# Two-layer decoder with adaptive modulation, mixed token mixers and squared-ReLU feed-forward

A Trainium2 kernel in Tile, and a series of changes to it. Each change is traced through the code, then its result is given.

The kernel runs two decoder layers over 512 tokens of width 1024, held as four 128-row tiles, with large matmuls done as three products of high and low parts. In layer 0, `first_projection` walks the hand-written list `START`, whose steps load tiles, compute row statistics, normalize, form the first two modulation vectors, transpose and multiply. While that list runs, `PINNED` keeps the vector, scalar and tensor instructions in program order on their engines, and `load` keeps the sync-queue loads in order. Tiles come from pools whose tags share a fixed number of slots, such as 25 for `unit` and six for each tag of `sp` that `small` uses. Semaphores follow from the tracked reads and writes of each tile, and a slot is handed on after the last access of its tile.

## The inputs

The reference program's inputs, by name, type and shape:

~~~text
x: float32 [1, 512, 1024]
c: float32 [1, 1024]
positions: int32 [1, 512]
w_ada: float32 [2, 1024, 6144]
b_ada: float32 [2, 6144]
w_in: float32 [2, 1024, 6660]
b_in: float32 [2, 6660]
w_pool: float32 [2, 4, 64, 64]
pool_scale: float32 [2, 256]
conv_w: float32 [2, 3, 256]
w_branch: float32 [2, 4, 256, 1024]
w_o: float32 [2, 1024, 1024]
ln1_g: float32 [2, 1024]
ln1_b: float32 [2, 1024]
w_up: float32 [2, 1024, 4096]
b_up: float32 [2, 4096]
w_down: float32 [2, 4096, 1024]
ln2_g: float32 [2, 1024]
ln2_b: float32 [2, 1024]
~~~

## The kernel

This version passes the check below. Parts that the changes do not touch are left out, as marked.

~~~python
from contextlib import ExitStack, nullcontext
import concourse.bass as bass
import concourse.tile as tile
from concourse import mybir
from concourse._compat import with_exitstack
F32 = mybir.dt.float32
F32R = mybir.dt.float32r
BF16 = mybir.dt.bfloat16
I32 = mybir.dt.int32
AF = mybir.ActivationFunctionType
ALU = mybir.AluOpType
AX = mybir.AxisListType
PSUM = bass.MemoryType.PSUM
P = 128
D = 1024
T = 512
NT = T // P
KD = D // P
DEPTH = 2
FF = 4096
ALPHA = (2 * DEPTH) ** 0.25
EPS = 1e-5
C_IDENT, C_ICNT, C_IW, C_INV, C_MASK, C_TRI = 0, 128, 160, 162, 163, 291
NCONST = 419
NKEPT = 163
UNITS = 25
RAW_BUFS = 2
WHL_BUFS = 4
WHB_BUFS = 2
AW_BUFS = 3
T2_BUFS = 5
T2_SLOT = 2304
W_SLOT = 2112
CP_PAD = 40
NH = 4
ATT_RATE = 1.25
ATT_RATE2 = 1.35
V_RATE = 0.75
SOON = 2
AHEAD = 200
AV_LATER = 1
ROT_FLUSH = 1
ADA_IN = 0.5
ADA_G0 = 0
ADA_GATES = 3.0
ADA_FOX = 2.4
ADA_UP = 2.2
MOD_ACT = 238
XN_ACT = 0b01
HELD_WHL = 0
IN_ORDER = 1
O_OUTER = 3
D_OUTER = 27
GROUPS = [(0, 1), (1, 1), (2, 2), (4, 2), (6, 1), (7, 1)]
START = [(t[0], int(t[1])) for t in (
    "x3 b0 p0 x0 x1 x2 L0 L1 L2 n3 A0 N3 m0 m1 B0 n2 N0 N1 c0 N2 A1 S0 t0 B1 W0 v0 S1 A2 W1 t1 v1 L3 L4 B2 M0 Q0 "
    "M1 W2 S2 A3 t2 v2 t3 B3 v3 Q1 t4 M2 W3 Q2 S3 L5 W4 M3 v4 Q3 t5 A4 B4 M4 v5 W5 S4 A5 W6 t6 Q4 M5 B5 Q5 W7 "
    "v6 S5 t7 v7 M6 R0 k0 Q6 M7 Q7").split()]
STOP = 0
PINNED = "VST"
@with_exitstack
def decoder_kernel(ctx, tc, x, c, positions, w_ada, b_ada, w_in, b_in, w_pool, pool_scale, conv_w,
                   w_branch, w_o, ln1_g, ln1_b, w_up, b_up, w_down, ln2_g, ln2_b, consts, out):
    nc = tc.nc
    G = nc.gpsimd
    pinned = set()
    class Engine:
        def __init__(self, letter, engine):
            self.letter, self.engine = letter, engine
        def __getattr__(self, name):
            f = getattr(self.engine, name)
            if self.letter not in pinned:
                return f
            def g(*args, **kwargs):
                return tc.keep_in_program_order(f(*args, **kwargs))
            return g
    V, S, TE = Engine("V", nc.vector), Engine("S", nc.scalar), Engine("T", nc.tensor)
    cp = ctx.enter_context(tc.tile_pool(name="cp", bufs=1))
    up = ctx.enter_context(tc.tile_pool(name="up", bufs=UNITS))
    wp = ctx.enter_context(tc.tile_pool(name="wp", bufs=1))
    tp = ctx.enter_context(tc.tile_pool(name="tp", bufs=T2_BUFS))
    sp = ctx.enter_context(tc.tile_pool(name="sp", bufs=6))
    cp.tile([P, CP_PAD], F32, name="pad")
    pp = ctx.enter_context(tc.tile_pool(name="pp", bufs=1, space=PSUM))
    cnt = [0]
    def nm(s):
        cnt[0] += 1
        return f"{s}_{cnt[0]}"
    def unit(shape=(P, 1024), dt=F32):
        return up.tile(list(shape), dt, tag="unit", name=nm("unit"))
    def t2(n=512, dt=F32):
        bytes_ = 2 if dt == BF16 else 4
        return tp.tile([P, T2_SLOT // bytes_], dt, tag="t2", name=nm("t2"))[:, 0:n]
    def small(n=1, tag="s1"):
        return sp.tile([P, n], F32, tag=tag, name=nm("s"))
    PB = {"mm": 3, "br": 1, "S": 2, "tr": 2}
    def bank(tag):
        return pp.tile([P, 512], F32, tag=tag, name=nm("ps_" + tag), bufs=PB[tag])
    def rd(ap):
        return ap.bitcast(F32)
    def split(hi, lo, src):
        S.copy(hi, src)
        V.tensor_tensor(lo, src, rd(hi), op=ALU.subtract)
    last_mm = [None]
    def mm3(ps, wh, wl, ah, al, first, last):
        TE.matmul(ps, wh, ah, start=first, stop=False)
        TE.matmul(ps, wh, al, start=False, stop=False)
        last_mm[0] = TE.matmul(ps, wl, ah, start=False, stop=last)
    def load(dst, src):
        ins = nc.sync.dma_start(dst, src)
        if ordered[0]:
            tc.keep_in_program_order(ins)
            ordered[1] = ins.ins.name
        else:
            tc.add_manual_dep(ins.ins, ordered[1], mybir.DependencyInfo(
                mybir.DependencyClass.NoSync, mybir.DependencyReason.DATA), reason="after the start")
        return ins
    ordered = [True, None]
    later = []
    def flush_stores():
        while later:
            G.dma_start(*later.pop(0))
    c8 = cp.tile([KD, P], F32, name="c8")
    cst = cp.tile([P, NKEPT], F32, name="cst")
    cst2 = t2()[:, 0:NCONST - NKEPT]
    S.dma_start(c8, c[0].rearrange("(r p) -> r p", p=P))
    S.dma_start(cst, consts[:, 0:NKEPT])
    aw0 = []
    for a in range(2):
        aw0.append(unit((P, 4, 2, P)))
        for q in range(2):
            S.dma_start(aw0[a][:, :, q],
                        w_ada[0, 512 * a:512 * a + 512, q * D:q * D + P].rearrange("(k p) m -> p k m", p=P))
    posi = t2(dt=I32)
    ident = cst[:, C_IDENT:C_IDENT + P]
    mhalf = cp.tile([P, 1], F32, name="mhalf")
    G.memset(mhalf, -0.5)
    uT = wp.tile([P, KD, 2, T], F32R, name="uT")
    HALF = [slice(0, 512), slice(512, 1024)]
    scol, ccol = cp.tile([P, KD], F32, name="scol"), cp.tile([P, KD], F32, name="ccol")
    ps = bank("tr")
    TE.transpose(ps[:, :KD], c8, ident[:KD, :KD])
    V.tensor_copy(ccol, ps[:, :KD])
    S.activation(scol, ccol, AF.Tanh, scale=0.5)
    V.tensor_scalar(scol, scol, 1.0, 0.5, op0=ALU.add, op1=ALU.mult)
    V.tensor_tensor(scol, scol, ccol, op=ALU.mult)
    def mean_rstd(xt, sums):
        nmean, rstd = small(), small()
        if len(sums) == 2:
            V.tensor_scalar(nmean, sums[0], sums[1], -1.0 / D, op0=ALU.add, op1=ALU.mult)
        else:
            V.tensor_scalar(nmean, sums[0], -1.0 / D, None, op0=ALU.mult)
        S.activation(t2(1024, BF16), xt, AF.Square, bias=nmean, accum_out=rstd)
        return nmean, rstd
    def finish_rstd(rstd):
        V.tensor_scalar(rstd, rstd, 1.0 / D, EPS, op0=ALU.mult, op1=ALU.add)
        G.tensor_tensor(rstd, rstd, mhalf, op=ALU.pow)
    def statistics(xt, by_act):
        if by_act:
            s0, mean, rstd = small(), small(), small()
            S.activation(t2(1024, BF16), xt, AF.Identity, scale=-1.0 / D, accum_out=s0)
            S.activation(t2(1024, BF16), xt, AF.Square, bias=s0, accum_out=rstd)
            V.tensor_scalar(mean, s0, -1.0, None, op0=ALU.mult)
            finish_rstd(rstd)
            return mean, rstd
        st, mv, rstd = small(12, "bn"), small(2, "mv"), small()
        for h in range(2):
            V.bn_stats(st[:, 6 * h:6 * h + 6], xt[:, HALF[h]])
        V.bn_aggr(mv, st.rearrange("p (a b) -> p a b", a=2))
        V.tensor_scalar(rstd, mv[:, 1:2], EPS, None, op0=ALU.add)
        G.tensor_tensor(rstd, rstd, mhalf, op=ALU.pow)
        return mv, rstd
    def normalize(xt, mv, rstd, by_act):
        if by_act:
            nb = small()
            V.tensor_scalar(nb, mv[:, 0:1], rstd, -1.0, op0=ALU.mult, op1=ALU.mult)
            S.activation(xt, xt, AF.Identity, bias=nb, scale=rstd)
        else:
            V.tensor_scalar(xt, xt, mv[:, 0:1], rstd, op0=ALU.subtract, op1=ALU.mult)
    maskb = cp.tile([P, T], BF16, name="maskb")
    tri = cp.tile([P, P], F32R, name="tri")
    ones32 = cp.tile([P, 2], F32, name="ones32")
    ones = cp.tile([P, P], F32R, name="ones")
    V.tensor_scalar(ones32, ident[:, 0:2], 0.0, 1.0, op0=ALU.mult, op1=ALU.add)
    def constants():
        V.tensor_scalar(ones, ident, 0.0, 1.0, op0=ALU.mult, op1=ALU.add)
        G.memset(maskb[:, 0:T - P], 0.0)
        V.tensor_copy(maskb[:, T - P:T], cst2[:, C_MASK - NKEPT:C_MASK - NKEPT + P])
        V.tensor_copy(tri, cst2[:, C_TRI - NKEPT:C_TRI - NKEPT + P])
    B_IN, B_GATE, B_UP, B_CONV, B_PS, B_ADA = 0, 20, 52, 84, 90, 92
    ADA_ROW = {0: B_ADA, 1: B_ADA + 8, 3: B_ADA + 16, 4: B_ADA + 24}
    cols, hgate, qbias, stage = [], [], [], []
    def bias_rows(l):
        st = unit()[:, 0:P]
        stage.append(st)
        def place(dst, src):
            if l:
                load(dst, src)
            else:
                G.dma_start(dst, src)
        def rows(dst, src, n):
            place(st[dst:dst + n, :], src.rearrange("(r p) -> r p", p=P))
        rows(B_ADA, b_ada[l, 0:2 * D], 16)
        rows(B_ADA + 16, b_ada[l, 3 * D:5 * D], 16)
        rows(B_IN, b_in[l, 0:2560], 20)
        rows(B_GATE, b_in[l, 2564:6660], 32)
        rows(B_UP, b_up[l], 32)
        place(st[B_CONV:B_CONV + 6, :], conv_w[l].rearrange("k (t p) -> (k t) p", p=P))
        rows(B_PS, pool_scale[l], 2)
    def bias_columns(l):
        st = stage[l]
        ps = bank("tr")
        n = B_ADA + 32
        TE.transpose(ps[:, :n], st[:n], ident[:n, :n])
        cl = cp.tile([P, n], F32, name=f"cols{l}")
        V.tensor_copy(cl, ps[:, :n])
        for ch in (1, 4):
            a = cl[:, ADA_ROW[ch]:ADA_ROW[ch] + KD]
            V.tensor_scalar(a, a, 1.0, None, op0=ALU.add)
        cols.append(cl)
        hg = cp.tile([P, 32], F32, name=f"hgate{l}")
        V.tensor_scalar(hg, cl[:, B_GATE:B_GATE + 32], 0.5, None, op0=ALU.mult)
        hgate.append(hg)
        qb = cp.tile([P, 18], F32, name=f"qb{l}")
        V.tensor_scalar(qb, cl[:, 0:18], 0.125, None, op0=ALU.mult)
        qbias.append(qb)
    dp = ctx.enter_context(tc.tile_pool(name="dp", bufs=1, space=bass.MemoryType.DRAM))
    xmid = dp.tile([2, T, D], F32, name="xmid")
    csd = dp.tile([P, 2, T], F32, name="csd")
    def angles():
        ang, kk = t2(), t2()
        V.tensor_copy(ang, posi)
        V.tensor_scalar(ang, ang, cst[:, C_INV:C_INV + 1], None, op0=ALU.mult)
        MAGIC = 12582912.0
        V.tensor_scalar(kk, ang, 0.15915494309189535, MAGIC, op0=ALU.mult, op1=ALU.add)
        V.tensor_scalar(kk, kk, MAGIC, None, op0=ALU.subtract)
        for part in (6.28125, 0.0019350051879882812, 3.0199159819812327e-07):
            V.scalar_tensor_tensor(ang, kk, -part, ang, op0=ALU.mult, op1=ALU.add)
        V.tensor_scalar(ang, ang, 3.1415925, -3.1415925, op0=ALU.min, op1=ALU.max)
        return ang, kk
    def rotary_tables(cossin, ang, kk):
        COS, SIN = cossin[:, 0], cossin[:, 1]
        S.activation(SIN, ang, AF.Sin)
        S.activation(kk, ang, AF.Sin, scale=0.5)
        V.tensor_tensor(kk, kk, kk, op=ALU.mult)
        V.tensor_scalar(COS, kk, -2.0, 1.0, op0=ALU.mult, op1=ALU.add)
        G.dma_start(csd, cossin)
    adac = [[None] * 6 for _ in range(DEPTH)]
    gate_row = [[None] * 6 for _ in range(DEPTH)]
    def ada_chunk(l, ch):
        acc = unit()
        gate = ch in (2, 5)
        if gate:
            G.memset(acc, 0.0)
            load(acc[0:1, :], b_ada[l:l + 1, ch * D:(ch + 1) * D])
        aws = []
        def load_next():
            h, k = divmod(len(aws), KD)
            aw = wp.tile([P, 512], F32, tag="aw", name=nm("aw"), bufs=AW_BUFS)
            c0 = ch * D + h * 512
            load(aw, w_ada[l, k * P:(k + 1) * P, c0:c0 + 512])
            aws.append(aw)
        for n in range(AW_BUFS):
            load_next()
        yield
        for n in range(2 * KD):
            h, k = divmod(n, KD)
            a = acc[:, h * 512:h * 512 + 512]
            if k == 0 and not gate:
                ins = V.tensor_scalar(a, aws[n], scol[:, 0:1], None, op0=ALU.mult)
            else:
                ins = V.scalar_tensor_tensor(a, aws[n], scol[:, k:k + 1], a, op0=ALU.mult, op1=ALU.add)
            if last_mm[0] is not None:
                tc.add_manual_dep(ins.ins, last_mm[0].ins.name, mybir.DependencyInfo(
                    mybir.DependencyClass.NoSync, mybir.DependencyReason.DATA), reason="behind the tile")
            if len(aws) < 2 * KD:
                load_next()
            yield
        hl = unit((P, 2, 512), F32R)
        up_, lo_ = slice(0, 64), slice(64, 128)
        for h in range(2):
            t = t2()[up_]
            S.copy(t, acc[lo_, HALF[h]])
            V.tensor_tensor(t, acc[up_, HALF[h]], t, op=ALU.add)
            S.copy(hl[up_, h], t)
            V.tensor_tensor(hl[lo_, h], t, rd(hl[up_, h]), op=ALU.subtract)
        yield
        if gate:
            row = unit()
            gate_row[l][ch] = row
        else:
            ac = cp.tile([P, KD], F32, name=f"ada{l}_{ch}")
            adac[l][ch] = ac
        def sums(h):
            ps = bank("br")
            TE.matmul(ps, ones, hl[:, h], start=True, stop=True)
            if gate:
                S.copy(row[:, HALF[h]], ps)
            else:
                d = t2().rearrange("p (t m) -> p t m", m=P)
                V.tensor_tensor(d, ps.rearrange("p (t m) -> p t m", m=P), ident.unsqueeze(1).broadcast_to([P, 4, P]),
                                op=ALU.mult)
                V.reduce_sum(ac[:, 4 * h:4 * h + 4], d, axis=AX.X)
                if h:
                    V.tensor_tensor(ac, ac, cols[l][:, ADA_ROW[ch]:ADA_ROW[ch] + KD], op=ALU.add)
        soon.append([0, lambda: sums(0)])
        soon.append([1, lambda: sums(1)])
    pending = []
    ada_debt = [0.0]
    def ada_step(rate=1):
        ada_debt[0] += rate
        while ada_debt[0] >= 1.0:
            ada_debt[0] -= 1.0
            while pending:
                try:
                    next(pending[0])
                    break
                except StopIteration:
                    pending.pop(0)
    def ada_flush():
        while pending:
            ada_step()
        soon_step(True)
    between = []
    soon = []
    def soon_step(all=False):
        for f in list(soon):
            f[0] -= 1
            if f[0] < 0 or all:
                soon.remove(f)
                f[1]()
    debt = [0.0]
    def between_step(rate):
        debt[0] += rate
        while debt[0] >= 1.0:
            debt[0] -= 1.0
            while between:
                try:
                    next(between[0])
                    break
                except StopIteration:
                    between.pop(0)
    def between_flush():
        while between:
            between_step(1)
    def inside(k, rate):
        if k % 4 == 0:
            ada_step(ada_rate[0] / 2)
        elif k % 4 == 2:
            between_step(rate / 2)
        elif k == 5:
            soon_step()
    def norm_tail(xt, gb, bb, ps):
        sums = [small(), small()]
        for h in range(2):
            cs = HALF[h]
            V.scalar_tensor_tensor(xt[:, cs], xt[:, cs], ALPHA, ps[h], op0=ALU.mult, op1=ALU.add,
                                   accum_out=sums[h])
        nmean, rstd = mean_rstd(xt, sums)
        t = unit()
        V.scalar_tensor_tensor(t, xt, nmean, gb, op0=ALU.add, op1=ALU.mult)
        finish_rstd(rstd)
        sums = [small(), small()]
        for h in range(2):
            cs = HALF[h]
            V.scalar_tensor_tensor(xt[:, cs], t[:, cs], rstd, bb[:, cs], op0=ALU.mult, op1=ALU.add,
                                   accum_out=sums[h])
        return sums
    def modulate(l, sc, sh, xt, sums, i):
        nmean, rstd = mean_rstd(xt, sums)
        finish_rstd(rstd)
        V.tensor_tensor(nmean, nmean, rstd, op=ALU.mult)
        xn = unit()
        for h in range(2):
            if XN_ACT >> h & 1:
                S.activation(xn[:, HALF[h]], xt[:, HALF[h]], AF.Identity, bias=nmean, scale=rstd)
            else:
                V.tensor_scalar(xn[:, HALF[h]], xt[:, HALF[h]], rstd, nmean, op0=ALU.mult, op1=ALU.add)
            ps = bank("tr")
            for j in range(4):
                k = 4 * h + j
                TE.transpose(ps[:, j * P:(j + 1) * P], xn[:, k * P:(k + 1) * P], ident)
            for j in range(4):
                k = 4 * h + j
                src, dst = ps[:, j * P:(j + 1) * P], xn[:, k * P:(k + 1) * P]
                b, a = adac[l][sh][:, k:k + 1], adac[l][sc][:, k:k + 1]
                if MOD_ACT >> k & 1:
                    S.activation(dst, src, AF.Identity, bias=b, scale=a)
                else:
                    V.tensor_scalar(dst, src, a, b, op0=ALU.mult, op1=ALU.add)
            v = xn[:, HALF[h]].rearrange("p (k t) -> p k t", t=P)
            split(uT[:, 4 * h:4 * h + 4, 0, i * P:(i + 1) * P], uT[:, 4 * h:4 * h + 4, 1, i * P:(i + 1) * P], v)
    def slot(shape, dt, tag, bufs):
        n, size = 1, (W_SLOT if tag in ("raw", "whl") else 512)
        for d in shape:
            n *= d
        t = wp.tile([P, size], dt, tag=tag, name=nm(tag), bufs=bufs)[:, 0:n]
        if len(shape) == 2:
            return t.rearrange("p (a b) -> p a b", b=shape[1])
        return t.rearrange("p (a b c) -> p a b c", b=shape[1], c=shape[2])
    def load_raw(shape, parts, tag="raw"):
        raw = slot(shape, F32, tag, RAW_BUFS)
        for dst, src in parts:
            last_load[0] = load(dst(raw), src)
        return raw
    last_load = [None]
    def whl(shape):
        return slot(shape, F32R, "whl", WHL_BUFS)
    def kcols(w, c0, n):
        return w[:, c0:c0 + n].rearrange("(k p) m -> p k m", p=P)
    def col_weights(w, c0, n=256):
        raw = load_raw((KD, n), [(lambda r: r, kcols(w, c0, n))])
        for j in range(n // P):
            t = whl((2, KD, P))
            with tc.high_priority(AHEAD):
                split(t[:, 0], t[:, 1], raw[:, :, j * P:(j + 1) * P])
            yield t
# ... lines 418 to 442 left out
    ada_rate = [0]
    def token_values(l, c0, n):
        w = w_in[l]
        raw = load_raw((KD, n), [(lambda r: r, kcols(w, c0, n))])
# ... lines 447 to 466 left out
    OWN = [slice(0, 64), slice(64, 128)]
    def stack_queries(src):
        q = unit((P, 2, T), F32R)
        for hh in range(2):
            own, other = OWN[hh], OWN[1 - hh]
            S.copy(q[own, hh], src[own])
            V.tensor_tensor(q[other, hh], src[own], rd(q[own, hh]), op=ALU.subtract)
        return q
# ... lines 475 to 514 left out
        def transpose(pts, i, pr_):
            tps = bank("tr")
            for j in range(i + 1):
                TE.transpose(tps[:, j * P:(j + 1) * P], pr_[:, j * P:(j + 1) * P], ident)
            src = tps.rearrange("p (j q) -> p j q", q=P)
            n = min(i + 1, 2)
            qc = slice(i * P, (i + 1) * P)
            split(pts[0][:, 0:n, qc], pts[1][:, 0:n, qc], src[:, 0:n])
            if i > 1:
                qc = slice((i - 2) * P, (i - 1) * P)
                split(pts[2][:, 0, 0:i - 1, qc], pts[2][:, 1, 0:i - 1, qc], src[:, 2:i + 1])
        def values(pr, hh, pts):
            own, other = OWN[hh], OWN[1 - hh]
            av = bank("mm")
            for j in range(NT):
                w = v2[j // 2][:, j % 2, pr, 2 * hh:2 * hh + 2].rearrange("p b d -> p (b d)")
                for a in range(2):
                    p = pts[a][:, j, j * P:T] if j < 2 else pts[2][:, a, j - 2, (j - 2) * P:2 * P]
                    TE.matmul(av[:, j * P:T], w, p, start=j + a == 0, stop=j + a == NT)
            y = t2()
            S.copy(y[own], av[other])
            V.scalar_tensor_tensor(y[own], y[own], vbias[own, pr:pr + 1], av[own], op0=ALU.add, op1=ALU.add)
            split(ys[pr][own, 0], ys[pr][own, 1], y[own])
        todo = []
        def run():
            for f in list(todo):
                f[0] -= 1
                if f[0] < 0:
                    todo.remove(f)
                    f[1]()
# ... lines 545 to 562 left out
    def forget_rows(z, qk, second):
# ... lines 564 to 581 left out
        for src in (acc, before):
            hl = [sp.tile([P, 16], F32R, tag="lh", name=nm("lh"), bufs=4) for _ in range(2)]
# ... lines 584 to 592 left out
        ch = sp.tile([P, 16], F32R, tag="lh", name=nm("ch"), bufs=4)
# ... lines 594 to 610 left out
        for a in range(2):
# ... lines 612 to 628 left out
            yield
    def bcast(row):
        b = unit()
        load(b, row.broadcast_to([P, 1024]))
        return b
    def out_project(w, grow, nk, n_outer, act, finish, g_row, b_row, xsrc):
# ... lines 635 to 637 left out
        def block(k, i, ah, al, wh, wl, halves=(0, 1)):
            cs = slice(i * P, (i + 1) * P)
            for h in halves:
                ns = slice(h * 512, h * 512 + 512)
                mm3(accs[i][h], ah[:, cs], al[:, cs], wh[:, ns], wl[:, ns], k == 0, k == nk - 1)
# ... lines 643 to 645 left out
        for k in range(nk):
            if k % 2 == 0:
                raw = load_raw((2, 1024), [(lambda r: r, w[k * P:(k + 2) * P, :].rearrange("(a p) m -> p a m", p=P))])
            if k < n_outer + HELD_WHL:
                t = whl((2, 1024))
# ... lines 651 to 653 left out
            V.tensor_tensor(raw[:, k % 2], raw[:, k % 2], grow, op=ALU.mult)
            split(wh, wl, raw[:, k % 2])
            ah, al = act(k)
            if k < n_outer:
                for i in range(NT):
                    block(k, i, ah, al, wh, wl)
            else:
                held.append((k, ah, al, wh, wl))
            if k == nk - 2:
                with tc.issue_after(last_load[0].ins):
                    rows += [bcast(g_row), bcast(b_row)]
                    xts = [unit() for _ in range(NT)]
                    for i in range(NT):
                        load(xts[i], xsrc[i * P:(i + 1) * P, :])
        for i in range(NT):
            with tc.issue_after(last_mm[0].ins) if i and IN_ORDER else nullcontext():
                if i < NT - 1:
                    for k, ah, al, wh, wl in held:
                        block(k, i, ah, al, wh, wl)
                else:
                    for h in range(2):
                        for k, ah, al, wh, wl in held:
                            block(k, i, ah, al, wh, wl, (h,))
            finish(i, xts[i], rows, accs[i])
    def first_projection(w, tiles, evac):
        n = 2 * len(tiles)
        banks = [bank(t) for t in ("mm", "mm", "mm", "br", "S", "S")[:n]]
        ada01 = cp.tile([P, 2, KD], F32, name="ada01")
        adac[0][0], adac[0][1] = ada01[:, 0], ada01[:, 1]
        wts = [None] * KD
        def load_ada(k0, g):
            kp = 4 // g
            aw = [unit((P, kp, 2, g * P)) for _ in range(2 * g)]
            for a, t in enumerate(aw):
                for q in range(2):
                    load(t[:, :, q], kcols(w_ada[0, kp * P * a:kp * P * (a + 1)], q * D + k0 * P, g * P))
            return aw
        def load_rows(k):
            raw = unit((P, n // 2, 256))
            a = 0
            while a < n // 2:
                b = a + 1
                while b < n // 2 and tiles[b] == tiles[b - 1] + 256:
                    b += 1
                load(raw[:, a:b].rearrange("p a m -> p (a m)"),
                     w[k * P:(k + 1) * P, tiles[a]:tiles[b - 1] + 256])
                a = b
            return raw
        def ada_first(k0, g, aw, both, part):
            kp = 4 // g
            for kk in range(4 * part, 4 * part + 4):
                src = aw[kk // kp][:, kk % kp].rearrange("p q m -> p (q m)")
                acc = both[:, kk % 2]
                if kk < 2:
                    V.tensor_scalar(acc, src, scol[:, kk:kk + 1], None, op0=ALU.mult)
                else:
                    V.scalar_tensor_tensor(acc, src, scol[:, kk:kk + 1], acc, op0=ALU.mult, op1=ALU.add)
            if part:
                V.tensor_tensor(both[:, 0], both[:, 0], both[:, 1], op=ALU.add)
        def ada_sums(k0, g, acc):
            ps = bank("tr")
            for m in range(2 * g):
                TE.matmul(ps[:, 2 * m:2 * m + 2], acc[:, m * P:(m + 1) * P], ones32, start=True, stop=True)
            V.tensor_tensor(ada01[:, :, k0:k0 + g],
                            ps[:, 0:4 * g].rearrange("p (q t a) -> p q t a", q=2, a=2)[:, :, :, 0],
                            cols[0][:, B_ADA:B_ADA + 16].rearrange("p (q k) -> p q k", q=2)[:, :, k0:k0 + g],
                            op=ALU.add)
        xT = [None] * KD
        def transpose(k):
            xT[k] = bank("tr")
            for i in range(NT):
                TE.transpose(xT[k][:, i * P:(i + 1) * P], xs[i][:, k * P:(k + 1) * P], ident)
        def prepare(k):
            ps = xT[k]
            v = t2()
            S.activation(v, ps, AF.Identity, bias=adac[0][0][:, k:k + 1], scale=adac[0][1][:, k:k + 1])
            split(uT[:, k, 0], uT[:, k, 1], v)
        def weights(k, raw):
            wts[k] = whl((2, n // 2, 256))
            split(wts[k][:, 0], wts[k][:, 1], raw)
        def products(k, part):
            for m in range(n // 2 * part, n // 2 * (part + 1)):
                ms = slice((m % 2) * P, (m % 2) * P + P)
                mm3(banks[m], wts[k][:, 0, m // 2, ms], wts[k][:, 1, m // 2, ms], uT[:, k, 0], uT[:, k, 1],
                    k == 0, k == KD - 1)
        raws, aws, accs = [None] * KD, [aw0], []
        def loads(gi):
            k0, g = GROUPS[gi]
            if gi:
                aws.append(load_ada(k0, g))
            for k in range(k0, k0 + g):
                raws[k] = load_rows(k)
        def first(gi, part):
            if not part:
                accs.append(unit((P, 2, 2 * GROUPS[gi][1] * P)))
            ada_first(*GROUPS[gi], aws[gi], accs[gi], part)
        def load_x(i):
            load(xs[i], x[0, i * P:(i + 1) * P, :])
        xs = [unit() for _ in range(NT)]
        stats = [None] * NT
        pinned.update(PINNED)
        for step in START:
            f, i = step
            if f == "x":
                load_x(i)
            elif f == "L":
                loads(i)
            elif f == "n":
                stats[i] = statistics(xs[i], False)
            elif f == "m":
                stats[i] = statistics(xs[i], True)
            elif f in "ND":
                normalize(xs[i], *stats[i], f == "N")
            elif f in "AB":
                first(i, f == "B")
            elif f == "S":
                ada_sums(*GROUPS[i], accs[i][:, 0])
            elif f == "b":
                bias_rows(0)
            elif f == "c":
                bias_columns(0)
            elif f == "p":
                G.dma_start(posi, positions.broadcast_to([P, T]))
                G.dma_start(cst2, consts[:, NKEPT:NCONST])
            elif f == "k":
                constants()
            elif f == "t":
                transpose(i)
            elif f == "v":
                prepare(i)
            elif f == "W":
                weights(i, raws[i])
            elif f in "MQ":
                products(i, f == "Q")
            elif f == "R":
                angs = angles()
        if STOP:
            return
        ordered[0] = False
        pinned.clear()
        for m in (0, 1, 2, 3, 4, 5):
            evac(m, banks[m])
        rotary_tables(cossin(), *angs)
    for l in range(DEPTH):
        pending += [ada_chunk(l, ch) for ch in (2, 3, 4)]
        qk = [None] * 4
        qf2 = [None] * 2
        def rotary_evac(idx, ps):
            scale = 0.125 if idx < 2 else 1.0
            b = (qbias[l] if idx < 2 else cols[l])[:, 8 + idx:9 + idx]
            if idx % 2 == 0:
                qf2[idx // 2] = unit((P, 2, T))
            S.activation(qf2[idx // 2][:, idx % 2], ps, AF.Identity, bias=b, scale=scale)
        SWAP = [p ^ 8 if p < 16 else p for p in range(32)]
        def rotate():
            COS, SIN = cs_[0][:, 0], cs_[0][:, 1]
            for idx in (0, 2, 1, 3):
                qf = qf2[idx // 2][:, idx % 2]
                a = t2()
                V.stream_shuffle(a, qf, SWAP)
                V.tensor_tensor(qf, qf, COS, op=ALU.mult)
# ... lines 815 to 818 left out
                else:
                    qk[idx] = stack_keys(qf)
                yield
        fqk = [None] * 4
        def fox_evac(idx, ps):
            if idx < 2:
                qf = t2()
                S.activation(qf, ps, AF.Identity, bias=qbias[l][:, 14 + idx:15 + idx], scale=0.125)
                fqk[idx] = stack_queries(qf)
            else:
                fqk[idx] = stack_keys(ps, cl[:, 14 + idx:15 + idx])
        def first_evac(idx, ps):
            if idx < 4:
                rotary_evac(idx, ps)
            else:
                fox_evac(idx - 4, ps)
        cs_ = []
        def cossin():
            cs_.append(unit((P, 2, T)))
            return cs_[0]
        if l:
            load(cossin(), csd)
        if l == 0:
            first_projection(w_in[l], [1024, 1280, 1792], first_evac)
# ... lines 843 to 850 left out
        for g in range(4):
            hp = slice(64 * (g % 2), 64 * (g % 2) + 64)
            load(wpool[0][hp, g // 2, hp], w_pool[l, g])
        between.append(rotate())
        v2, _ = token_values(l, 1536, 256)
        if ROT_FLUSH:
            between_flush()
        split(wpool[1][:, 0], wpool[1][:, 1], wpool[0])
        y_moba, y_fox = [None, None], [None, None]
        between.append(attention(qk, v2, None, y_moba, cols[l][:, 12:14], 3))
        cl = cols[l]
        y_pool = [None, None]
        def pool_evac(idx, ps):
            pe = t2(528)
            G.memset(pe[:, 0:16], 0.0)
            pv = pe[:, 16:528]
            S.activation(pv, ps, AF.Identity, bias=cl[:, idx:idx + 1])
            cur, w = pe, 1
            sums = {}
            for lvl in range(4 if idx else 2):
                nxt = t2(528)
                if lvl < 3:
                    G.memset(nxt[:, 0:16], 0.0)
                V.tensor_tensor(nxt[:, 16:528], cur[:, 16:528], cur[:, 16 - w:528 - w], op=ALU.add)
                cur, w = nxt, 2 * w
                sums[w] = nxt
            pooled = t2()
            for g in range(2):
                hp = slice(64 * g, 64 * g + 64)
                s = sums[(2, 4, 8, 16)[2 * idx + g]]
                V.scalar_tensor_tensor(pooled[hp, :], s[hp, 16:528], cst[hp, C_IW + idx:C_IW + idx + 1],
                                       pe[hp, 16:528], op0=ALU.mult, op1=ALU.subtract)
                V.tensor_tensor(pooled[hp, 0:16], s[hp, 16:32],
                                cst[hp, C_ICNT + 16 * idx:C_ICNT + 16 * idx + 16], op=ALU.mult)
# ... lines 885 to 887 left out
            def mix():
                yp = bank("br")
                mm3(yp, wpool[1][:, 0, idx], wpool[1][:, 1, idx], ph[:, 0], ph[:, 1], True, True)
                y = unit((P, 2, T), F32R)
                sc = cl[:, B_PS + idx:B_PS + idx + 1]
                S.activation(y[:, 0], yp, AF.Identity, scale=sc)
                V.scalar_tensor_tensor(y[:, 1], yp, sc, rd(y[:, 0]), op0=ALU.mult, op1=ALU.subtract)
                y_pool[idx] = y
# ... lines 896 to 923 left out
        def mixers_evac(idx, ps):
            if idx < 2:
                conv_evac(idx, ps)
            elif idx < 4:
                pool_evac(idx - 2, ps)
            else:
                conv_evac(idx - 2, ps)
# ... lines 931 to 934 left out
        def gates(n, ys):
            for dp in range(4):
# ... lines 937 to 939 left out
                for j in range(2):
# ... lines 941 to 944 left out
                    tb = wp.tile([P, 2, 2, P], F32R, tag="whb", name=nm("whb"), bufs=WHB_BUFS)
# ... lines 946 to 983 left out
        pending += [ada_chunk(l, 5)] + ([ada_chunk(l + 1, 0), ada_chunk(l + 1, 1)] if l + 1 < DEPTH else [])
        def finish1(i, xt, rows, ps):
            st = norm_tail(xt, *rows, ps)
            later.append((xmid[0, i * P:(i + 1) * P, :], xt))
            modulate(l, 4, 3, xt, st, i)
# ... lines 989 to 991 left out
        def up_evac(idx, ps):
            r = t2()
            S.activation(r, ps, AF.Relu, bias=cl[:, B_UP + idx:B_UP + idx + 1])
            S.activation(hts[idx // 2][:, idx % 2], r, AF.Square)
# ... lines 996 to 998 left out
        def h_hl(k):
            t = unit((P, 2, T), F32R)
            split(t[:, 0], t[:, 1], hts[k // 2][:, k % 2])
            return t[:, 0], t[:, 1]
        def finish2(i, xt, rows, ps):
            last = l + 1 == DEPTH
            st = norm_tail(xt, *rows, ps)
            if last:
                for h in range(2):
                    nc.sync.dma_start(out[0, i * P:(i + 1) * P, HALF[h]], xt[:, HALF[h]])
            else:
                later.append((xmid[1][i * P:(i + 1) * P, :], xt))
                modulate(l + 1, 1, 0, xt, st, i)
        out_project(w_down[l], gate_row[l][5], FF // P, D_OUTER, h_hl, finish2,
                    ln2_g[l:l + 1, :], ln2_b[l:l + 1, :], xmid[0])
_INS = ["x", "c", "positions", "w_ada", "b_ada", "w_in", "b_in", "w_pool", "pool_scale", "conv_w",
# ... lines 1015 to 1033 left out
def kernel(**inputs):
# ... lines 1035 to 1039 left out
    for name in _INS:
        a = np.ascontiguousarray(inputs[name])
        arrays[f"in_{name}_dram"] = a
        args.append(nc.dram_tensor(f"in_{name}_dram", a.shape, mybir.dt.from_np(a.dtype), kind="ExternalInput").ap())
    cst = _constants()
    arrays["in_consts_dram"] = cst
    args.append(nc.dram_tensor("in_consts_dram", cst.shape, F32, kind="ExternalInput").ap())
    args.append(nc.dram_tensor("out_0_dram", (1, T, D), F32, kind="ExternalOutput").ap())
# ... lines 1048 to 1052 left out
~~~

## The check

Each version is built for the chip and then run in the instruction-level simulator with its race detector on. The run must end, and the outputs must be finite and agree with the reference within bounds. A version can fail by a data race (a PSUM bank conflict among them), a semaphore race, a deadlock, NaN or inf, wrong values, a read of memory that it has not written, or a refusal by the build. The simulator fills memory that was never written with NaN and refuses most reads of bytes that still belong to an earlier tile. Tile gives a tile its slot at its first write; tiles of one tag take their slots in the order in which the code first writes them, while other ready work may be reordered; a deadlock over slots is found when the kernel is built.

## Change 1, to the kernel above

~~~diff
--- before.py
+++ after.py
@@ -53,7 +53,7 @@
 D_OUTER = 27
 GROUPS = [(0, 1), (1, 1), (2, 2), (4, 2), (6, 1), (7, 1)]
 START = [(t[0], int(t[1])) for t in (
-    "x3 b0 p0 x0 x1 x2 L0 L1 L2 n3 A0 N3 m0 m1 B0 n2 N0 N1 c0 N2 A1 S0 t0 B1 W0 v0 S1 A2 W1 t1 v1 L3 L4 B2 M0 Q0 "
+    "b0 p0 x2 L0 L1 L2 n3 A0 B0 e3 m0 e0 n2 m1 e1 N3 N0 N1 e2 c0 N2 A1 S0 t0 B1 W0 v0 S1 A2 W1 t1 v1 L3 L4 B2 M0 Q0 "
     "M1 W2 S2 A3 t2 v2 t3 B3 v3 Q1 t4 M2 W3 Q2 S3 L5 W4 M3 v4 Q3 t5 A4 B4 M4 v5 W5 S4 A5 W6 t6 Q4 M5 B5 Q5 W7 "
     "v6 S5 t7 v7 M6 R0 k0 Q6 M7 Q7").split()]
 STOP = 0
@@ -125,12 +125,15 @@
     cst2 = t2()[:, 0:NCONST - NKEPT]
     S.dma_start(c8, c[0].rearrange("(r p) -> r p", p=P))
     S.dma_start(cst, consts[:, 0:NKEPT])
-    aw0 = []
+    aw0, xs = [], [unit() for _ in range(NT)]
     for a in range(2):
         aw0.append(unit((P, 4, 2, P)))
         for q in range(2):
-            S.dma_start(aw0[a][:, :, q],
-                        w_ada[0, 512 * a:512 * a + 512, q * D:q * D + P].rearrange("(k p) m -> p k m", p=P))
+            tc.keep_in_program_order(nc.sync.dma_start(
+                aw0[a][:, :, q],
+                w_ada[0, 512 * a:512 * a + 512, q * D:q * D + P].rearrange("(k p) m -> p k m", p=P)))
+    for i in (3, 0, 1):
+        S.dma_start(xs[i], x[0, i * P:(i + 1) * P, :])
     posi = t2(dt=I32)
     ident = cst[:, C_IDENT:C_IDENT + P]
     mhalf = cp.tile([P, 1], F32, name="mhalf")
@@ -170,10 +173,12 @@
         V.tensor_scalar(rstd, mv[:, 1:2], EPS, None, op0=ALU.add)
         G.tensor_tensor(rstd, rstd, mhalf, op=ALU.pow)
         return mv, rstd
-    def normalize(xt, mv, rstd, by_act):
+    def negated_mean(mv, rstd):
+        nb = small()
+        V.tensor_scalar(nb, mv[:, 0:1], rstd, -1.0, op0=ALU.mult, op1=ALU.mult)
+        return nb
+    def normalize(xt, mv, rstd, nb, by_act):
         if by_act:
-            nb = small()
-            V.tensor_scalar(nb, mv[:, 0:1], rstd, -1.0, op0=ALU.mult, op1=ALU.mult)
             S.activation(xt, xt, AF.Identity, bias=nb, scale=rstd)
         else:
             V.tensor_scalar(xt, xt, mv[:, 0:1], rstd, op0=ALU.subtract, op1=ALU.mult)
@@ -749,7 +754,6 @@
             ada_first(*GROUPS[gi], aws[gi], accs[gi], part)
         def load_x(i):
             load(xs[i], x[0, i * P:(i + 1) * P, :])
-        xs = [unit() for _ in range(NT)]
         stats = [None] * NT
         pinned.update(PINNED)
         for step in START:
@@ -775,6 +779,8 @@
             elif f == "p":
                 G.dma_start(posi, positions.broadcast_to([P, T]))
                 G.dma_start(cst2, consts[:, NKEPT:NCONST])
+            elif f == "e":
+                stats[i] = stats[i] + (negated_mean(*stats[i]),)
             elif f == "k":
                 constants()
             elif f == "t":
~~~

This change issues the `aw0` loads on the sync queue and the loads of `xs[3]`, `xs[0]` and `xs[1]` on the scalar queue, makes `nb` in new `e` steps, and reorders `START`. Two things are to be checked: whether the six `s1` slots suffice for the pinned order up to `N3`, and whether each `xs` tile is loaded before `statistics` reads it.

`small()` uses tag `s1` by default, and pool `sp` has `bufs=6`. By first write, `START` asks for `rstd` at `n3`, `nb` at `e3`, `s0`, `rstd` and `mean` at `m0`, and `nb` at `e0`: six tiles. The `rstd` of `n2` takes the slot of the first `s0`, last read by `V.tensor_scalar(mean, s0, -1.0, None, op0=ALU.mult)`. The `s0` of `m1` takes the slot of the first `mean`, last read at `e0`.

Six are now held: `rstd` and `nb` of tile 3, `rstd` and `nb` of tile 0, `rstd` of tile 2, `s0` of tile 1. The `AF.Square` of `m1` needs a seventh for `accum_out=rstd`. The first five are read by the activations of `N3`, `N0` and `N2`, which `PINNED` keeps behind that Square on the scalar engine. The sixth is read by the Square itself. Nothing can release a slot.

For the loads, one `xs` list remains. `S.dma_start(xs[i], ...)` writes tiles 3, 0 and 1, and `x2` writes tile 2, all ahead of their tracked readers. The slot circle alone stops the build.

Verdict: it deadlocks.

Result: the version deadlocked.

~~~text
DeadlockException: Deadlock detected!
Tile s_43_203 (needed by I-207, InstActivation from kernel.py::75) is waiting for a slot of tag 's1' of pool 'sp' (bufs=6); all of that tag's slots are held by s_29_163, s_31_179, s_34_183, s_37_191, s_40_195, s_41_201.
If the tiles on a line above must be live at the same time, raise bufs= for their tag or give some of them another tag.
  line 1054, in kernel: with tile.TileContext(nc) as tc:
~~~

## Change 2, to the kernel above

~~~diff
--- before.py
+++ after.py
@@ -202,7 +202,7 @@
             place(st[dst:dst + n, :], src.rearrange("(r p) -> r p", p=P))
         rows(B_ADA, b_ada[l, 0:2 * D], 16)
         rows(B_ADA + 16, b_ada[l, 3 * D:5 * D], 16)
-        rows(B_IN, b_in[l, 0:2560], 20)
+        rows(B_IN, b_in[l, 0:2304], 18)
         rows(B_GATE, b_in[l, 2564:6660], 32)
         rows(B_UP, b_up[l], 32)
         place(st[B_CONV:B_CONV + 6, :], conv_w[l].rearrange("k (t p) -> (k t) p", p=P))
@@ -253,58 +253,41 @@
         if gate:
             G.memset(acc, 0.0)
             load(acc[0:1, :], b_ada[l:l + 1, ch * D:(ch + 1) * D])
-        aws = []
-        def load_next():
-            h, k = divmod(len(aws), KD)
-            aw = wp.tile([P, 512], F32, tag="aw", name=nm("aw"), bufs=AW_BUFS)
-            c0 = ch * D + h * 512
-            load(aw, w_ada[l, k * P:(k + 1) * P, c0:c0 + 512])
-            aws.append(aw)
-        for n in range(AW_BUFS):
-            load_next()
-        yield
-        for n in range(2 * KD):
-            h, k = divmod(n, KD)
-            a = acc[:, h * 512:h * 512 + 512]
-            if k == 0 and not gate:
-                ins = V.tensor_scalar(a, aws[n], scol[:, 0:1], None, op0=ALU.mult)
-            else:
-                ins = V.scalar_tensor_tensor(a, aws[n], scol[:, k:k + 1], a, op0=ALU.mult, op1=ALU.add)
-            if last_mm[0] is not None:
-                tc.add_manual_dep(ins.ins, last_mm[0].ins.name, mybir.DependencyInfo(
-                    mybir.DependencyClass.NoSync, mybir.DependencyReason.DATA), reason="behind the tile")
-            if len(aws) < 2 * KD:
-                load_next()
-            yield
-        hl = unit((P, 2, 512), F32R)
-        up_, lo_ = slice(0, 64), slice(64, 128)
         for h in range(2):
-            t = t2()[up_]
-            S.copy(t, acc[lo_, HALF[h]])
-            V.tensor_tensor(t, acc[up_, HALF[h]], t, op=ALU.add)
-            S.copy(hl[up_, h], t)
-            V.tensor_tensor(hl[lo_, h], t, rd(hl[up_, h]), op=ALU.subtract)
+            for k in range(KD):
+                aw = wp.tile([P, 512], F32, tag="aw", name=nm("aw"), bufs=AW_BUFS)
+                c0 = ch * D + h * 512
+                load(aw, w_ada[l, k * P:(k + 1) * P, c0:c0 + 512])
+                a = acc[:, h * 512:h * 512 + 512]
+                if k == 0 and not gate:
+                    V.tensor_scalar(a, aw, scol[:, 0:1], None, op0=ALU.mult)
+                else:
+                    V.scalar_tensor_tensor(a, aw, scol[:, k:k + 1], a, op0=ALU.mult, op1=ALU.add)
+                yield
+        hl = [unit((P, 2, 512), F32R) for _ in range(2)]
+        for h in range(2):
+            split(hl[h][:, 0], hl[h][:, 1], acc[:, h * 512:h * 512 + 512])
         yield
         if gate:
             row = unit()
-            gate_row[l][ch] = row
         else:
             ac = cp.tile([P, KD], F32, name=f"ada{l}_{ch}")
-            adac[l][ch] = ac
-        def sums(h):
+        for h in range(2):
             ps = bank("br")
-            TE.matmul(ps, ones, hl[:, h], start=True, stop=True)
+            TE.matmul(ps, ones, hl[h][:, 0], start=True, stop=False)
+            TE.matmul(ps, ones, hl[h][:, 1], start=False, stop=True)
             if gate:
-                S.copy(row[:, HALF[h]], ps)
+                S.copy(row[:, h * 512:h * 512 + 512], ps)
             else:
                 d = t2().rearrange("p (t m) -> p t m", m=P)
                 V.tensor_tensor(d, ps.rearrange("p (t m) -> p t m", m=P), ident.unsqueeze(1).broadcast_to([P, 4, P]),
                                 op=ALU.mult)
                 V.reduce_sum(ac[:, 4 * h:4 * h + 4], d, axis=AX.X)
-                if h:
-                    V.tensor_tensor(ac, ac, cols[l][:, ADA_ROW[ch]:ADA_ROW[ch] + KD], op=ALU.add)
-        soon.append([0, lambda: sums(0)])
-        soon.append([1, lambda: sums(1)])
+        if gate:
+            gate_row[l][ch] = row
+        else:
+            V.tensor_tensor(ac, ac, cols[l][:, ADA_ROW[ch]:ADA_ROW[ch] + KD], op=ALU.add)
+            adac[l][ch] = ac
     pending = []
     ada_debt = [0.0]
     def ada_step(rate=1):
~~~

This change rewrites `ada_chunk` to load one `aw` tile per step, split the full accumulator and sum it in place without `soon`, and loads 18 `B_IN` rows instead of 20. Two things are to be checked: whether every row of `st` that `bias_columns` transposes is written, and whether `adac` and `gate_row` are set before their readers are traced.

`bias_rows` fills `st` by row ranges. `B_IN` now covers rows 0 to 17, `B_GATE` 20 to 51, `B_UP` 52 to 83, `B_CONV` 84 to 89, `B_PS` 90 and 91, and the two `B_ADA` blocks 92 to 123. Rows 18 and 19 have no writer. `st` is the fourth `unit` tile to be written, after both `aw0` tiles and `xs[3]`, so with 25 slots its slot is fresh and those rows hold the fill, NaN.

In step `c0`, `n = B_ADA + 32` is 124, and `TE.transpose(ps[:, :n], st[:n], ident[:n, :n])` reads all 124 rows. Rows 18 and 19 become columns 18 and 19 of `ps` on 128 partitions, and `V.tensor_copy(cl, ps[:, :n])` would carry them into `cols`.

`adac[l][ch] = ac` and `gate_row[l][ch] = row` run in the generator's last `next`, before `StopIteration` lets `ada_step` pop it, so an empty `pending` means both are set. `prepare` uses `adac[0][0]` and `adac[0][1]`, which `first_projection` sets itself. The fault is the transpose of two unwritten rows, which puts NaN in PSUM.

Verdict: it produces NaN or inf.

Result: the version produced NaN or inf.

~~~text
NonfiniteError: ps_tr_47_216 has 256 nan elements, 1.6129032258064515%
~~~

## Change 3, to the kernel above

~~~diff
--- before.py
+++ after.py
@@ -53,7 +53,7 @@
 D_OUTER = 27
 GROUPS = [(0, 1), (1, 1), (2, 2), (4, 2), (6, 1), (7, 1)]
 START = [(t[0], int(t[1])) for t in (
-    "x3 b0 p0 x0 x1 x2 L0 L1 L2 n3 A0 N3 m0 m1 B0 n2 N0 N1 c0 N2 A1 S0 t0 B1 W0 v0 S1 A2 W1 t1 v1 L3 L4 B2 M0 Q0 "
+    "b0 p0 x2 L0 L1 L2 n3 A0 B0 e3 m0 e0 n2 m1 e1 N3 N0 N1 e2 c0 N2 A1 S0 t0 B1 W0 v0 S1 A2 W1 t1 v1 L3 L4 B2 M0 Q0 "
     "M1 W2 S2 A3 t2 v2 t3 B3 v3 Q1 t4 M2 W3 Q2 S3 L5 W4 M3 v4 Q3 t5 A4 B4 M4 v5 W5 S4 A5 W6 t6 Q4 M5 B5 Q5 W7 "
     "v6 S5 t7 v7 M6 R0 k0 Q6 M7 Q7").split()]
 STOP = 0
~~~

This change replaces the first line of `START` with an order that has `e` steps, moves the statistics ahead of the normalizations and keeps `x2` as its `x` step. Two things are to be checked: whether the `s1` slots suffice for the pinned order up to `N3`, and whether `xs[0]`, `xs[1]` and `xs[3]` are written before `statistics` reads them.

The loop over `START` has no branch for `e`, so `e3`, `e0`, `e1` and `e2` do nothing, and `normalize` still makes `nb` in the `N` steps. By first write, tag `s1` with six slots serves `rstd` at `n3`, `s0`, `rstd` and `mean` at `m0`, `rstd` at `n2`, and `s0` at `m1`. The `rstd` of `m1` takes the slot of the first `s0`, already read for the last time.

The next request is `mean` at `m1`, written by `V.tensor_scalar(mean, s0, -1.0, None, op0=ALU.mult)`. That instruction itself reads the `s0` still held. The other five are `rstd` of tiles 3, 0, 2 and 1 and `mean` of tile 0. They wait for `N3`, `N0`, `N2` and `N1`, each of which starts with the vector instruction for `nb`. `PINNED` keeps those behind the waiting one, so the circle closes.

There is a second fault. Only `x2` remains of the `x` steps, so `load_x` never writes `xs[3]`, `xs[0]` or `xs[1]`, which `n3`, `m0` and `m1` read. That would show in simulation; the slot deadlock is found earlier, when the kernel is built.

Verdict: it deadlocks.

Result: the version deadlocked.

~~~text
DeadlockException: Deadlock detected!
Tile s_40_195 (needed by I-201, InstTensorScalarPtr from kernel.py::75) is waiting for a slot of tag 's1' of pool 'sp' (bufs=6); all of that tag's slots are held by s_29_160, s_32_177, s_33_178, s_38_188, s_39_194, s_41_196.
If the tiles on a line above must be live at the same time, raise bufs= for their tag or give some of them another tag.
  line 1048, in kernel: with tile.TileContext(nc) as tc:
~~~

## Change 4, to the kernel above

~~~diff
--- before.py
+++ after.py
@@ -53,7 +53,7 @@
 D_OUTER = 27
 GROUPS = [(0, 1), (1, 1), (2, 2), (4, 2), (6, 1), (7, 1)]
 START = [(t[0], int(t[1])) for t in (
-    "x3 b0 p0 x0 x1 x2 L0 L1 L2 n3 A0 N3 m0 m1 B0 n2 N0 N1 c0 N2 A1 S0 t0 B1 W0 v0 S1 A2 W1 t1 v1 L3 L4 B2 M0 Q0 "
+    "b0 p0 x2 L0 L1 L2 n3 A0 B0 e3 m0 e0 n2 m1 e1 N3 N0 N1 e2 c0 N2 A1 S0 t0 B1 W0 v0 S1 A2 W1 t1 v1 L3 L4 B2 M0 Q0 "
     "M1 W2 S2 A3 t2 v2 t3 B3 v3 Q1 t4 M2 W3 Q2 S3 L5 W4 M3 v4 Q3 t5 A4 B4 M4 v5 W5 S4 A5 W6 t6 Q4 M5 B5 Q5 W7 "
     "v6 S5 t7 v7 M6 R0 k0 Q6 M7 Q7").split()]
 STOP = 0
@@ -125,12 +125,15 @@
     cst2 = t2()[:, 0:NCONST - NKEPT]
     S.dma_start(c8, c[0].rearrange("(r p) -> r p", p=P))
     S.dma_start(cst, consts[:, 0:NKEPT])
-    aw0 = []
+    aw0, xs = [], [unit() for _ in range(NT)]
     for a in range(2):
         aw0.append(unit((P, 4, 2, P)))
         for q in range(2):
-            S.dma_start(aw0[a][:, :, q],
-                        w_ada[0, 512 * a:512 * a + 512, q * D:q * D + P].rearrange("(k p) m -> p k m", p=P))
+            tc.keep_in_program_order(nc.sync.dma_start(
+                aw0[a][:, :, q],
+                w_ada[0, 512 * a:512 * a + 512, q * D:q * D + P].rearrange("(k p) m -> p k m", p=P)))
+    for i in (3, 0, 1):
+        S.dma_start(xs[i], x[0, i * P:(i + 1) * P, :])
     posi = t2(dt=I32)
     ident = cst[:, C_IDENT:C_IDENT + P]
     mhalf = cp.tile([P, 1], F32, name="mhalf")
@@ -157,23 +160,25 @@
         G.tensor_tensor(rstd, rstd, mhalf, op=ALU.pow)
     def statistics(xt, by_act):
         if by_act:
-            s0, mean, rstd = small(), small(), small()
+            s0, mean, rstd = small(), small(1, "mean"), small(1, "rs")
             S.activation(t2(1024, BF16), xt, AF.Identity, scale=-1.0 / D, accum_out=s0)
             S.activation(t2(1024, BF16), xt, AF.Square, bias=s0, accum_out=rstd)
             V.tensor_scalar(mean, s0, -1.0, None, op0=ALU.mult)
             finish_rstd(rstd)
             return mean, rstd
-        st, mv, rstd = small(12, "bn"), small(2, "mv"), small()
+        st, mv, rstd = small(12, "bn"), small(2, "mv"), small(1, "rs")
         for h in range(2):
             V.bn_stats(st[:, 6 * h:6 * h + 6], xt[:, HALF[h]])
         V.bn_aggr(mv, st.rearrange("p (a b) -> p a b", a=2))
         V.tensor_scalar(rstd, mv[:, 1:2], EPS, None, op0=ALU.add)
         G.tensor_tensor(rstd, rstd, mhalf, op=ALU.pow)
         return mv, rstd
-    def normalize(xt, mv, rstd, by_act):
+    def negated_mean(mv, rstd):
+        nb = small(1, "nb")
+        V.tensor_scalar(nb, mv[:, 0:1], rstd, -1.0, op0=ALU.mult, op1=ALU.mult)
+        return nb
+    def normalize(xt, mv, rstd, nb, by_act):
         if by_act:
-            nb = small()
-            V.tensor_scalar(nb, mv[:, 0:1], rstd, -1.0, op0=ALU.mult, op1=ALU.mult)
             S.activation(xt, xt, AF.Identity, bias=nb, scale=rstd)
         else:
             V.tensor_scalar(xt, xt, mv[:, 0:1], rstd, op0=ALU.subtract, op1=ALU.mult)
@@ -775,6 +780,8 @@
             elif f == "p":
                 G.dma_start(posi, positions.broadcast_to([P, T]))
                 G.dma_start(cst2, consts[:, NKEPT:NCONST])
+            elif f == "e":
+                stats[i] = stats[i] + (negated_mean(*stats[i]),)
             elif f == "k":
                 constants()
             elif f == "t":
~~~

This change moves the `aw0` and early `x` loads to other queues, creates `xs` near the top of `decoder_kernel`, adds `e` steps with a reordered `START`, and gives the statistics separate tags. Two things are to be checked: whether the slots of `s1`, `rs` and `nb` suffice for the pinned order, and whether the `xs` tiles read in `first_projection` are those the scalar queue loads.

Each tag that `small` uses has six slots. Through `N2`, `s1` serves two `s0` tiles, from `m0` and `m1`. Tag `rs` serves four `rstd` tiles, from `n3`, `m0`, `n2` and `m1`. Tag `nb` serves four, from `e3`, `e0`, `e1` and `e2`, and `mean` serves two. No request has to wait for a release, so the pinned order can be built.

The top of `decoder_kernel` makes a list `xs`, and `S.dma_start(xs[i], x[0, i * P:(i + 1) * P, :])` writes its tiles 3, 0 and 1. `first_projection` still holds `xs = [unit() for _ in range(NT)]`. That assignment makes `xs` local there, so `load_x`, `transpose` and the `START` steps use four new tiles, and the loaded ones have no reader in it.

Of the new tiles only `xs[2]` is loaded, by step `x2`. The first step to read one is `n3`: `V.bn_stats` reads both halves of the local `xs[3]`, which nothing has written. `m0` and `m1` would read `xs[0]` and `xs[1]` in the same state. On a chip the statistics would come from leftover bytes.

Verdict: it reads memory that it has not written, or goes out of bounds.

Result: the version read memory that it had not written, or went out of bounds.

~~~text
RuntimeError: Attempt to read data for sbuf tensor unit_19_123 (id: 27) accessed memory that's uninitialized
~~~

## Change 5, to the kernel above

This one passes the check and is taken as given; a later change starts from it.

~~~diff
--- before.py
+++ after.py
@@ -125,7 +125,7 @@
     cst2 = t2()[:, 0:NCONST - NKEPT]
     S.dma_start(c8, c[0].rearrange("(r p) -> r p", p=P))
     S.dma_start(cst, consts[:, 0:NKEPT])
-    aw0 = []
+    aw0, xs = [], [unit() for _ in range(NT)]
     for a in range(2):
         aw0.append(unit((P, 4, 2, P)))
         for q in range(2):
@@ -749,7 +749,6 @@
             ada_first(*GROUPS[gi], aws[gi], accs[gi], part)
         def load_x(i):
             load(xs[i], x[0, i * P:(i + 1) * P, :])
-        xs = [unit() for _ in range(NT)]
         stats = [None] * NT
         pinned.update(PINNED)
         for step in START:
~~~

## Change 6, on top of change 5

~~~diff
--- before.py
+++ after.py
@@ -53,7 +53,7 @@
 D_OUTER = 27
 GROUPS = [(0, 1), (1, 1), (2, 2), (4, 2), (6, 1), (7, 1)]
 START = [(t[0], int(t[1])) for t in (
-    "x3 b0 p0 x0 x1 x2 L0 L1 L2 n3 A0 N3 m0 m1 B0 n2 N0 N1 c0 N2 A1 S0 t0 B1 W0 v0 S1 A2 W1 t1 v1 L3 L4 B2 M0 Q0 "
+    "b0 p0 x2 L0 L1 L2 n3 A0 B0 e3 m0 e0 n2 m1 e1 N3 N0 N1 e2 c0 N2 A1 S0 t0 B1 W0 v0 S1 A2 W1 t1 v1 L3 L4 B2 M0 Q0 "
     "M1 W2 S2 A3 t2 v2 t3 B3 v3 Q1 t4 M2 W3 Q2 S3 L5 W4 M3 v4 Q3 t5 A4 B4 M4 v5 W5 S4 A5 W6 t6 Q4 M5 B5 Q5 W7 "
     "v6 S5 t7 v7 M6 R0 k0 Q6 M7 Q7").split()]
 STOP = 0
@@ -129,8 +129,11 @@
     for a in range(2):
         aw0.append(unit((P, 4, 2, P)))
         for q in range(2):
-            S.dma_start(aw0[a][:, :, q],
-                        w_ada[0, 512 * a:512 * a + 512, q * D:q * D + P].rearrange("(k p) m -> p k m", p=P))
+            tc.keep_in_program_order(nc.sync.dma_start(
+                aw0[a][:, :, q],
+                w_ada[0, 512 * a:512 * a + 512, q * D:q * D + P].rearrange("(k p) m -> p k m", p=P)))
+    for i in (3, 0, 1):
+        S.dma_start(xs[i], x[0, i * P:(i + 1) * P, :])
     posi = t2(dt=I32)
     ident = cst[:, C_IDENT:C_IDENT + P]
     mhalf = cp.tile([P, 1], F32, name="mhalf")
@@ -157,23 +160,25 @@
         G.tensor_tensor(rstd, rstd, mhalf, op=ALU.pow)
     def statistics(xt, by_act):
         if by_act:
-            s0, mean, rstd = small(), small(), small()
+            s0, mean, rstd = small(), small(1, "mean"), small(1, "rs")
             S.activation(t2(1024, BF16), xt, AF.Identity, scale=-1.0 / D, accum_out=s0)
             S.activation(t2(1024, BF16), xt, AF.Square, bias=s0, accum_out=rstd)
             V.tensor_scalar(mean, s0, -1.0, None, op0=ALU.mult)
             finish_rstd(rstd)
             return mean, rstd
-        st, mv, rstd = small(12, "bn"), small(2, "mv"), small()
+        st, mv, rstd = small(12, "bn"), small(2, "mv"), small(1, "rs")
         for h in range(2):
             V.bn_stats(st[:, 6 * h:6 * h + 6], xt[:, HALF[h]])
         V.bn_aggr(mv, st.rearrange("p (a b) -> p a b", a=2))
         V.tensor_scalar(rstd, mv[:, 1:2], EPS, None, op0=ALU.add)
         G.tensor_tensor(rstd, rstd, mhalf, op=ALU.pow)
         return mv, rstd
-    def normalize(xt, mv, rstd, by_act):
+    def negated_mean(mv, rstd):
+        nb = small(1, "nb")
+        V.tensor_scalar(nb, mv[:, 0:1], rstd, -1.0, op0=ALU.mult, op1=ALU.mult)
+        return nb
+    def normalize(xt, mv, rstd, nb, by_act):
         if by_act:
-            nb = small()
-            V.tensor_scalar(nb, mv[:, 0:1], rstd, -1.0, op0=ALU.mult, op1=ALU.mult)
             S.activation(xt, xt, AF.Identity, bias=nb, scale=rstd)
         else:
             V.tensor_scalar(xt, xt, mv[:, 0:1], rstd, op0=ALU.subtract, op1=ALU.mult)
@@ -774,6 +779,8 @@
             elif f == "p":
                 G.dma_start(posi, positions.broadcast_to([P, T]))
                 G.dma_start(cst2, consts[:, NKEPT:NCONST])
+            elif f == "e":
+                stats[i] = stats[i] + (negated_mean(*stats[i]),)
             elif f == "k":
                 constants()
             elif f == "t":
~~~

This change loads `aw0` on the sync queue and three `xs` tiles on the scalar queue, makes `nb` in `e` steps under a reordered `START`, and gives the statistics separate tags. Two things are to be checked: whether each `xs` tile used by `statistics` and `normalize` is loaded first, and whether the slots of `s1`, `mean`, `rs` and `nb` suffice for the pinned order.

One `xs` list exists, made beside `aw0`, and `first_projection` reads it through its enclosing scope. `S.dma_start(xs[i], x[0, i * P:(i + 1) * P, :])` writes tiles 3, 0 and 1 ahead of the `START` loop, and `x2` writes tile 2 ahead of `n2`. Each reader is traced after its load and so waits on that copy's semaphore. The Trainium skill's page "DMA: Bandwidth & Descriptors" states that the full increment of 16 means all data has landed.

`normalize` now takes `nb`, and `stats[i]` has its third entry only after step `e`. The order has `e3`, `e0` and `e1` ahead of `N3`, `N0` and `N1`, and `e2` ahead of `N2`.

Each tag that `small` uses has six slots. `s1` serves `s0` of `m0` and `m1`, two tiles, and `mean` likewise two. `rs` serves four `rstd` tiles, from `n3`, `m0`, `n2` and `m1`. `nb` serves four. None reaches six, so no pinned instruction waits for a slot that a later one must release.

Verdict: it passes the check.

Result: the version passed the check.

## Change 7, on top of change 6

~~~diff
--- before.py
+++ after.py
@@ -166,7 +166,7 @@
             V.tensor_scalar(mean, s0, -1.0, None, op0=ALU.mult)
             finish_rstd(rstd)
             return mean, rstd
-        st, mv, rstd = small(12, "bn"), small(2, "mv"), small(1, "rs")
+        st, mv, rstd = small(12, "bn"), small(2, "mv"), small()
         for h in range(2):
             V.bn_stats(st[:, 6 * h:6 * h + 6], xt[:, HALF[h]])
         V.bn_aggr(mv, st.rearrange("p (a b) -> p a b", a=2))
@@ -174,7 +174,7 @@
         G.tensor_tensor(rstd, rstd, mhalf, op=ALU.pow)
         return mv, rstd
     def negated_mean(mv, rstd):
-        nb = small(1, "nb")
+        nb = small()
         V.tensor_scalar(nb, mv[:, 0:1], rstd, -1.0, op0=ALU.mult, op1=ALU.mult)
         return nb
     def normalize(xt, mv, rstd, nb, by_act):
~~~

This change puts the `rstd` of the `bn_stats` branch and the `nb` of `negated_mean` back under the shared tag `s1`. Two things are to be checked: whether an `s1` slot can come free for `nb` at `e1` and `e2` under the pinned order, and whether each `rstd` and `nb` keeps its slot until its `normalize` has read it.

The `by_act` branch keeps `small(1, "mean")` and `small(1, "rs")`, so `m0` and `m1` each take one `s1` slot, for `s0`. By first write, `s1` serves `rstd` at `n3`, `nb` at `e3`, `s0` at `m0`, `nb` at `e0`, `rstd` at `n2` and `s0` at `m1`: six tiles for six slots. Both `s0` tiles are last read by `V.tensor_scalar(mean, s0, -1.0, None, op0=ALU.mult)`, in `m0` and `m1`. Those instructions precede `e1` on the pinned vector engine, the `AF.Square` that also reads each `s0` precedes `N3` on the pinned scalar engine, and none of them waits for an `N` step, so two slots are free for `nb` at `e1` and at `e2`. The total is then `rstd` of 3 and 2 and `nb` of 3, 0, 1 and 2, exactly six, without counting any release by `N3`.

A slot is released only after every access of its tile. The last access of each `nb` and each `rstd` is `S.activation(xt, xt, AF.Identity, bias=nb, scale=rstd)`. The two slots handed on are those of `s0`, which that activation does not read. The `rstd` tiles of 0 and 1 use two of the six `rs` slots.

Verdict: it passes the check.

Result: the version passed the check.

## Change 8, on top of change 6

~~~diff
--- before.py
+++ after.py
@@ -129,11 +129,8 @@
     for a in range(2):
         aw0.append(unit((P, 4, 2, P)))
         for q in range(2):
-            tc.keep_in_program_order(nc.sync.dma_start(
-                aw0[a][:, :, q],
-                w_ada[0, 512 * a:512 * a + 512, q * D:q * D + P].rearrange("(k p) m -> p k m", p=P)))
-    for i in (3, 0, 1):
-        S.dma_start(xs[i], x[0, i * P:(i + 1) * P, :])
+            S.dma_start(aw0[a][:, :, q],
+                        w_ada[0, 512 * a:512 * a + 512, q * D:q * D + P].rearrange("(k p) m -> p k m", p=P))
     posi = t2(dt=I32)
     ident = cst[:, C_IDENT:C_IDENT + P]
     mhalf = cp.tile([P, 1], F32, name="mhalf")
@@ -160,7 +157,7 @@
         G.tensor_tensor(rstd, rstd, mhalf, op=ALU.pow)
     def statistics(xt, by_act):
         if by_act:
-            s0, mean, rstd = small(), small(1, "mean"), small(1, "rs")
+            s0, mean, rstd = small(), small(), small()
             S.activation(t2(1024, BF16), xt, AF.Identity, scale=-1.0 / D, accum_out=s0)
             S.activation(t2(1024, BF16), xt, AF.Square, bias=s0, accum_out=rstd)
             V.tensor_scalar(mean, s0, -1.0, None, op0=ALU.mult)
~~~

This change returns the `aw0` loads to the scalar queue, removes the three `S.dma_start` calls into `xs`, and puts `mean` and `rstd` of the `by_act` branch under `s1`. Two things are to be checked: whether the six `s1` slots cover `m0` and `m1` under the pinned order, and whether `xs[3]`, `xs[0]` and `xs[1]` are written before `statistics` reads them.

In the `by_act` branch `s0`, `mean` and `rstd` now use tag `s1`, so `m0` and `m1` together ask for three and three: six tiles for six slots, with no release needed. The `rstd` of the `bn_stats` branch stays under `rs`, two tiles from `n3` and `n2`, and `nb` has four tiles in its own tag. The pinned order can be given its slots.

`xs` is the one list made beside `aw0`. Its printed loads were `S.dma_start(xs[i], ...)` for tiles 3, 0 and 1, now removed, and `load_x`, which runs only on an `x` step. `START` begins `b0 p0 x2 L0 L1 L2 n3`, and `x2` is its only `x` step, so only `xs[2]` is ever loaded.

Step `n3` is the first to read one of the others. `V.bn_stats` reads `xs[3]` while nothing has written it, and the in-place activation of `N3` comes later. `m0` and `m1` read `xs[0]` and `xs[1]` in the same state. On a chip the rows would be normalized from leftover bytes.

Verdict: it reads memory that it has not written, or goes out of bounds.

Result: the version read memory that it had not written, or went out of bounds.

~~~text
RuntimeError: Attempt to read data for sbuf tensor unit_5_82 (id: 12) accessed memory that's uninitialized
~~~
